# A change to a kernel

A Trainium2 kernel in raw Bass. Each change is traced through the code before it is run; then its result is given, and at the end why.

## The inputs

From the reference program:

~~~python
D_MODEL = 1024
BATCH = 1
SEQ = 256
DEPTH = 1
CHUNK = 64
D_MIX = 2 * D_MODEL
SSD_WIDTH = D_MIX // 2
SSD_HEAD_DIM = 64
SSD_HEADS = SSD_WIDTH // SSD_HEAD_DIM
SSD_GROUPS = 2
SSD_HPG = SSD_HEADS // SSD_GROUPS
SSD_STATE = 128
SSD_CONV = 4
SSD_CONV_CH = SSD_WIDTH + 2 * SSD_GROUPS * SSD_STATE
SC_WIDTH = D_MIX - SSD_WIDTH
SC_GROUP_DIM = 64
SC_GROUPS = SC_WIDTH // SC_GROUP_DIM
SC_CONV = 3
IN_COLS = SSD_WIDTH + SSD_CONV_CH + SSD_HEADS + 3 * SC_WIDTH
N_EXPERT_GROUPS = 4
EXPERTS_PER_GROUP = 8
N_EXPERTS = N_EXPERT_GROUPS * EXPERTS_PER_GROUP
TOP_K_IN_GROUP = 2
D_FF_EXPERT = D_MODEL // 2
EXPERT_BLOCK = 128
EPS = 1e-6
DEPTH_2 = 4
N_MIXERS = 3
N_FOX_LAYERS = (DEPTH_2 + 2) // 3
N_GLA_LAYERS = (DEPTH_2 + 1) // 3
N_GDN_LAYERS = DEPTH_2 // 3
RMS_EPS = 1e-6
FOX_HEADS = 8
FOX_HEAD_DIM = D_MODEL // FOX_HEADS
FOX_WIDTH = FOX_HEADS * FOX_HEAD_DIM
FOX_BLOCK = 128
FOX_FGATE_BIAS = 3.0
FOX_IN_DIM = 4 * FOX_WIDTH + FOX_HEADS
GLA_HEADS = 4
GLA_RANK = 16
def setup_inputs(seed=0):
    out = dict(first_inputs(seed))
    for name, value in second_inputs(seed + 1).items():
        if name != "x":
            out[name + "_2"] = value
    return out
def setup_inputs(seed=0):
    import zlib
    import numpy as np
    out = dict(_drawn_inputs(seed))
    spreads = {}
    factors = {'fox_q_gain_2': 8.0, 'fox_k_gain_2': 8.0, 'gla_o_gain_2': 4.555, 'gdn_o_gain_2': 5.685}
    for name, (base, spread) in spreads.items():
        noise = np.random.default_rng([zlib.crc32(name.encode()), seed]).standard_normal(out[name].shape)
        drawn = base * np.exp(spread * noise) if base else spread * noise
        out[name] = jnp.asarray(drawn.astype(out[name].dtype))
    for name, factor in factors.items():
        out[name] = (out[name] * factor).astype(out[name].dtype)
    return out
~~~

## The kernel

This version passes the check below. Parts that the changes do not touch are left out, as marked.

~~~python
from contextlib import ExitStack
import concourse.bass as bass
from concourse import mybir
F32 = mybir.dt.float32
F32R = mybir.dt.float32r
I32 = mybir.dt.int32
ALU = mybir.AluOpType
ACT = mybir.ActivationFunctionType
AX = mybir.AxisListType
P = 128
T = 256
NT = T // P
D = 1024
# ... lines 14 to 19 left out
UNITS = 4
UNIT = SLOT // UNITS
PARTS = 3
# ... lines 23 to 35 left out
VEC_A = [("ssd_conv_w", 48), ("ssd_conv_b", 12), ("ssd_norm", 8), ("sc_conv_w", 24), ("sc_norm", 8),
         ("norm_mix", 8), ("norm_ffn", 8), ("fox_q_gain", 2), ("fox_k_gain", 2), ("gla_o_gain", 2),
         ("gla_b_gate", 4), ("gdn_o_gain", 1)]
VEC_B = [("norm_w", 32), ("gdn_conv_w", 64)]
NA = sum(n for _, n in VEC_A)
NB = sum(n for _, n in VEC_B)
VCOL = {}
for _tab, _start in ((VEC_A, 0), (VEC_B, P)):
    for _name, _n in _tab:
        VCOL[_name] = _start
        _start += _n
LAYERS = ["ssd", "fox0", "gla", "gdn", "fox1"]
KINDS = {"ssd": ["channels"] * 11,
         "fox0": ["channels"] * 4 + ["tokens"] * 2 + ["channels"] * 2,
         "gla": ["channels"] * 2 + ["tokens"] * 2 + ["channels"] * 2,
         "gdn": ["channels"] * 6}
KINDS["fox1"] = KINDS["fox0"]
PROJ_BLOCKS = {_l: len(KINDS[_l]) for _l in LAYERS}
PROJ_BASE, _n = {}, 0
for _l in LAYERS:
    PROJ_BASE[_l] = _n
    _n += 2 * PROJ_BLOCKS[_l]
OUT_GROUPS = {_l: 2 if _l == "ssd" else 1 for _l in LAYERS}
UNIT_BASE, PAIR_BASE, _n, _m = {}, {}, 0, 0
for _l in LAYERS:
    UNIT_BASE[_l] = _n
    UNIT_BASE[_l + "_out"] = _n + UNITS * PROJ_BLOCKS[_l]
    _n += UNITS * (PROJ_BLOCKS[_l] + 2 * OUT_GROUPS[_l])
    PAIR_BASE[_l] = _m
    _m += 4 * OUT_GROUPS[_l]
RING_BASE, _n = {}, 0
for _l in LAYERS:
    RING_BASE[_l] = _n
    _n += PROJ_BLOCKS[_l]
    RING_BASE[_l + "_out"] = _n
    _n += 2 * OUT_GROUPS[_l]
    if _l == "ssd":
        RING_BASE["moe"] = _n
        _n += NQ * MOE_STEPS
ROWN = {}
_n = 0
for _name, _tiles in (("sc", 8), ("ssd", 8), ("fox0", 16), ("gla", 8), ("gdn_qk", 8), ("gdn_o", 8), ("fox1", 16)):
    ROWN[_name] = (len(ROWN), _n, _tiles)
    _n += _tiles
SOFT_USE = {"ssd": 1, "fox0": 2, "gdn": 3, "fox1": 4}
ROW_USE = {"ssd": 1, "fox0": 2, "gdn": 3, "fox1": 4}
SHARE = {"ssd": 4, "gla": 2}
SPREAD_BASE, SPREAD_END, _n = {}, [], 0
for _name in ROWN:
    SPREAD_BASE[_name] = _n
    _, _before, _tiles = ROWN[_name]
    for _i in range(_tiles // 2 // SHARE.get(_name, 1)):
# ... lines 88 to 93 stand in the diff
SQS = ["ssd", "moe", "final", "fox0", "gla", "gdn", "fox1"]
HALVED = ("moe", "gla", "gdn", "fox1")
SQ_BEFORE, _n = {}, 0
# ... lines 97 to 99 left out
def build(nc, x_in, norm_mix, w_in, ssd_conv_w, ssd_conv_b, dt_bias, a_log, d_skip, ssd_norm, sc_conv_w,
          sc_norm, w_out, norm_ffn, w_router_group, w_router_expert, w_gate, w_up, w_down, final_norm,
          norm_w, fox_w_in, fox_b_f, fox_q_gain, fox_k_gain, fox_w_out, gla_w_in, gla_w_gate_up, gla_b_gate,
          gla_o_gain, gla_w_out, gdn_w_in, gdn_conv_w, gdn_a_log, gdn_dt_bias, gdn_o_gain, gdn_w_out, out):
    ctx = ExitStack()
    with ctx:
# ... lines 106 to 114 left out
        w_h, w_l = sb("w_h", [P, PARTS, UNIT], F32R), sb("w_l", [P, PARTS, UNIT], F32R)
        cm = sb("cm", [P, 44, T])
        vtm = sb("vtm", [P, NT, D])
# ... lines 118 to 146 left out
        cmf = cm[:].rearrange("p a b -> p (a b)")
# ... lines 148 to 231 left out
        def unit_of(u):
            for l in LAYERS:
                i, m = (u - UNIT_BASE[l]) // UNITS, (u - UNIT_BASE[l]) % UNITS
                if 0 <= i < PROJ_BLOCKS[l] + 2 * OUT_GROUPS[l]:
                    n = RING_BASE[l] + i
                    w = ring[:, n % SLOTS, :].rearrange("p (c n) -> p c n", n=BLK)
                    if i < PROJ_BLOCKS[l] and KINDS[l][i] == "channels":
                        return n, w[:, :, m * P:(m + 1) * P], P
                    return n, w[:, 2 * m:2 * m + 2, :], BLK
        def part(x, u, width):
            return x[:, u % PARTS, :].rearrange("p (c n) -> p c n", n=width)
        def bank_units(layer, b):
            if KINDS[layer][b // 2] == "channels":
                return UNIT_BASE[layer] + 2 * b + 2
            return UNIT_BASE[layer] + UNITS * (b // 2 + 1)
# ... lines 247 to 271 left out
        def _(sp):
# ... lines 273 to 288 left out
            def load_small(loads, done):
                for dst, src in loads:
                    sp.dma_start(dst, src, allow_slow_non_contiguous=True).then_inc(done, 16)
            for t in range(NT):
                sp.dma_start(x_res[:, t, :], x_in[0, t * P:(t + 1) * P, :]).then_inc(s["x_loaded"], 16)
            def put(n, halves):
# ... lines 295 to 297 left out
                for dst, src in halves:
                    sp.dma_start(dst, src).then_inc(ready[i], 16)
# ... lines 300 to 303 left out
            for l in LAYERS:
# ... lines 305 to 311 left out
                for i in range(2 * groups):
                    g = groups - 1 - i // 2
                    put_block(RING_BASE[l + "_out"] + i, wo_of[l][g * D:(g + 1) * D, :], BLK * (i % 2))
                if l == "ssd":
# ... lines 316 to 318 left out
                    with sp.Fori(1, NQ) as q:
                        for j in range(MOE_STEPS):
# ... lines 321 to 323 left out
                            for dst, src in moe_halves(i, q, j):
                                sp.dma_start(dst, src).then_inc(ready[i], 16)
                    sp.wait_ge(s["rt_passes"], 1)
                    passes = sp.value_load(count_i[0:1, 0:1], min_val=1, max_val=T // CAP)
                    with sp.If(passes > 1):
                        sp.wait_ge(s["ring_used"], NQ * MOE_STEPS)
                        with sp.Fori(1, passes) as p:
                            with sp.Fori(0, NQ) as q:
                                for j in range(MOE_STEPS):
                                    for dst, src in moe_halves(0, q, j):
                                        sp.dma_start(dst, src).then_inc(ov_ready, 16)
                                    sp.wait_ge(ov_used, (p - 1) * (NQ * MOE_STEPS) + q * MOE_STEPS + (j + 1))
                                    sp.sem_inc(s["sp_turn"], 1)
            for k in range(4):
                n, t = k // 2, k % 2
                sp.wait_ge(s["x_ready"], X_BEFORE["end"] - 3 + k)
# ... lines 340 to 343 left out
        def _(pool):
# ... lines 345 to 368 left out
            select(earlier[:], ALU.is_ge, 0.0, -1, [[1, 8], [-1, 8]], 0)
            select(negmask[:, 1, :], ALU.is_ge, -1e30, 0, [[-1, P]], 1)
# ... lines 371 to 381 stand in the diff
            def link(ins):
                n_link[0] += 1
# ... lines 384 to 387 left out
            srcs = {"ssd_conv_w": ssd_conv_w, "ssd_conv_b": ssd_conv_b, "ssd_norm": ssd_norm, "sc_conv_w": sc_conv_w,
                    "sc_norm": sc_norm, "norm_mix": norm_mix, "norm_ffn": norm_ffn, "fox_q_gain": fox_q_gain,
                    "fox_k_gain": fox_k_gain, "gla_o_gain": gla_o_gain, "gla_b_gate": gla_b_gate,
                    "gdn_o_gain": gdn_o_gain, "norm_w": norm_w, "gdn_conv_w": gdn_conv_w}
            for tab, dst in zip((VEC_A, VEC_B), staged):
                at = 0
                for name, k in tab:
                    src = srcs[name]
                    flat = src.rearrange("a b c -> (a b c)") if len(src.shape) == 3 else src.rearrange("a b -> (a b)")
# ... lines 397 to 408 left out
            def high(end):
                for u in range(n_high[0], end):
                    n, w, width = unit_of(u)
                    act.wait_ge(ready[n % SLOTS], slot_value(n))
                    if u >= PARTS:
                        act.wait_ge(s["unit_done"], u - PARTS + 1)
                    af(part(w_h, u, width), w, ACT.Copy).then_inc(s["high_ready"], 1)
                n_high[0] = max(n_high[0], end)
            def layer_start(name):
                if name == "ssd":
                    act.wait_ge(s["x_loaded"], 16 * NT)
                    square_sum(name)
                elif name == "fox0":
                    for t in range(NT):
                        act.wait_ge(s["gained"], t + 1)
                        af(sqf[:, t * D:(t + 1) * D], vtm[:, t, :], ACT.Square, accum_out=ss[:, 8 + t:9 + t]).then_inc(s["ss_ready"], 1)
                else:
                    half_sum(name, 0)
                    if name != "moe":
                        high(UNIT_BASE[name] + 2)
                    half_sum(name, 1)
                if name not in ("ssd", "moe"):
                    high(UNIT_BASE[name] + 3)
            def out_high(name, pair, src, n=1):
                k = 2 * (pair % 4)
                if pair >= 4:
                    act.wait_ge(s["unit_done"], UNIT_BASE[name + "_out"] + UNITS + pair % 4 + 1)
                af(hnT_h[:, k:k + 2 * n, :], src, ACT.Copy).then_inc(s["out_high"], n)
            def norm_copies(u, col, split=True):
                for b in (0, 2):
                    act.wait_ge(s["turned"], 4 * u + b + 1)
# ... lines 440 to 446 left out
            def copy_bank(layer, b, dst, scale=1.0):
                g = PROJ_BASE[layer] + b
                done = bank_units(layer, b)
                high(min(done + PARTS, UNIT_BASE[layer + "_out"] + PARTS))
                act.wait_ge(s["unit_done"], done)
                af(dst, bank[g % 4][:], ACT.Copy, scale=scale).then_inc(s["proj_copied"], 1)
            def own_copies(layer, banks):
                act.wait_ge(s["proj_copied"], PROJ_BASE[layer] + banks)
            def squares(name, k, src):
                _, before, _ = ROWN[name]
# ... lines 457 to 459 left out
                af(sq[:, g % 2].rearrange("p a b -> p (a b)"), src, ACT.Square).then_inc(s["sq_ready"], 1)
            def silu_z(li, z0, summed):
                act.wait_ge(s["sq_summed"], summed)
                for b in (0, 1):
                    af(sq[:, b].rearrange("p a b -> p (a b)"), cmf[:, (z0 + 4 * b) * T:(z0 + 4 * b + 4) * T],
                       ACT.Tanh).then_inc(s["z_tanh"], 1)
            def softplus_row(k, src, dst, parts):
                act.wait_ge(s["row_arg"], k)
                link(af(dst[0:parts], src[0:parts], ACT.Exp, scale=-1.0))
                af(dst[0:parts], dst[0:parts], ACT.Ln, bias=1.0).then_inc(s["row_ln"], 1)
            layer_start("ssd")
            act.wait_ge(s["small_loaded"], 16 * N_EARLY)
            af(ncols[0:16, 0:1], cols[0:16, 0:1], ACT.Exp)
            af(ncols[0:8, 1:2], cols[0:8, 4:5], ACT.Exp).then_inc(s["cols_ready"], 1)
            act.wait_ge(s["vec_ready"], 1)
# ... lines 475 to 490 stand in the diff
            own_copies("ssd", 22)
            silu_z(0, 0, 2)
            act.wait_ge(s["spread_used"], 4)
            out_high("ssd", 0, tiles(36, 8), 4)
# ... lines 495 to 506 left out
            for k in range(2):
                act.wait_ge(s["ssd_yready"], k + 1)
                act.wait_ge(s["z_ready"], 2)
                if k == 0:
                    high(UNIT_BASE["ssd_out"] + UNITS)
                squares("ssd", k, cmf[:, (8 + 4 * k) * T:(12 + 4 * k) * T])
            high(UNIT_BASE["ssd_out"] + 2 * UNITS + PARTS)
            for b in range(4):
                act.wait_ge(s["spread_used"], 4 + b + 1)
                out_high("ssd", 4 + b, tiles(8 + 2 * b, 2))
            high(UNIT_BASE["ssd_out"] + 4 * UNITS)
# ... lines 518 to 520 left out
            norm_copies(1, VCOL["norm_ffn"], False)
            act.wait_ge(s["rt_arg"], 1)
            for t in range(NT):
                af(r_eg[:, t, :], r_lg[:, t, 0:NG], ACT.Exp, bias=r_n[:, t, 0:1], accum_out=r_gs[:, t, :])
                x = af(r_ex[:, t, :], r_es[:, t, :], ACT.Exp, bias=r_n[:, t, 1:2])
            x.then_inc(s["rt_exp"], 1)
            def act_quad(it, used, base):
                act.wait_ge(used, base + STEPS_UP)
                af(m_tanh, bank[0][:], ACT.Tanh, scale=0.5).then_inc(s["moe_tanh"], 1)
# ... lines 530 to 548 left out
            def fox(occ, li, name):
                u = NORMS.index(name)
# ... lines 551 to 558 left out
                for b in range(4):
                    copy_bank(name, 8 + b, vtm[:, b % 2, (b // 2) * BLK:(b // 2 + 1) * BLK])
# ... lines 561 to 564 left out
                def exponentials(h):
                    act.wait_ge(s["fox_l"], occ * FOX_H + h + 1)
                    for t, (a, b) in enumerate(((0, P), (P, 3 * P))):
                        i = af(f_p[h % 2][:, a:b], f_l[h % 2][:, a:b], ACT.Exp, bias=f_n[:, h % 2, t:t + 1],
# ... lines 569 to 582 left out
                high(UNIT_BASE[name + "_out"] + 2 * UNITS)
            def gla():
                layer_start("gla")
                norm_copies(NORMS.index("gla"), VCOL["norm_w"] + 8)
                for b in range(4):
                    copy_bank("gla", b, cmf[:, 2 * b * T:(2 * b + 2) * T])
                    if b == 2:
                        act.wait_ge(s["gla_arg"], 1)
                        link(af(tf(20, 4), tf(20, 4), ACT.Exp, scale=-1.0))
                        af(tf(20, 4), tf(20, 4), ACT.Ln, bias=1.0).then_inc(s["gla_ln"], 1)
                for b in range(4):
                    copy_bank("gla", 4 + b, vtm[:, b % 2, (b // 2) * BLK:(b // 2 + 1) * BLK])
                    if b:
                        act.wait_ge(s["gla_dec"], 1)
                        dst, src, scale = ((20, 16, 1.0), (24, 16, -1.0), (28, 28, 1.0))[b - 1]
                        af(tf(dst, 4), tf(src, 4), ACT.Exp, scale=scale / 16).then_inc(s["gla_exp"], 1)
                for b in range(4):
                    copy_bank("gla", 8 + b, cmf[:, (8 + 2 * b) * T:(10 + 2 * b) * T], 0.5)
                own_copies("gla", 12)
# ... lines 602 to 607 left out
                for k in range(2):
                    act.wait_ge(s["gla_oc"], 2 * k + 2)
                    squares("gla", k, tf(32 + 4 * k, 4))
                for b in range(4):
                    act.wait_ge(s["spread_used"], ROWN["gla"][1] // 2 + b + 1)
                    out_high("gla", b, tiles(8 + 2 * b, 2))
                high(UNIT_BASE["gla_out"] + 2 * UNITS)
            def gdn():
                layer_start("gdn")
                norm_copies(NORMS.index("gdn"), VCOL["norm_w"] + 16)
                softplus_row(SOFT_USE["gdn"], rows[:, 1, :], rows[:, 2, :], 8)
                act.wait_ge(s["gdn_row_free"], 1)
# ... lines 620 to 627 stand in the diff
                            act.wait_ge(s["gdn_conv_done"], k)
                            squares("gdn_qk", k - 1, tf(4 * (k - 1), 4))
                own_copies("gdn", 12)
# ... lines 631 to 656 left out
                for b in range(4):
                    act.wait_ge(s["spread_used"], ROWN["gdn_o"][1] // 2 + b + 1)
                    out_high("gdn", b, tiles(16 + 2 * b, 2))
                high(UNIT_BASE["gdn_out"] + 2 * UNITS)
            fox(0, 1, "fox0")
            gla()
            gdn()
            fox(1, 4, "fox1")
        @block.vector
        def _(dve):
# ... lines 667 to 672 left out
            def inverse_root(dst, x, t, done=None):
                link(v.tensor_scalar(dst.bitcast(I32), x.bitcast(I32), -0.5, RSQRT_SEED, ALU.mult, ALU.add))
                for k in range(3):
# ... lines 676 to 678 left out
                    if k == 2 and done is not None:
                        i.then_inc(done[0], 1)
                        dve.wait_ge(done[0], done[1])
                    else:
                        link(i)
            def token_scale(name):
# ... lines 685 to 695 left out
                    link(v.scalar_tensor_tensor(out=ss[:, 2:4], in0=ss[:, 0:2], scalar=1.0 / D, in1=ss[:, 10:12],
                                                op0=ALU.mult, op1=ALU.add))
                else:
# ... lines 699 to 704 stand in the diff
                v.tensor_tensor(hnT_l[:, k:k + 2 * n, :], src, hnT_h[:, k:k + 2 * n, :].bitcast(F32),
                                ALU.subtract).then_inc(s["out_low"], n)
            def moe_norm(col):
                u = NORMS.index("moe")
                for b, src in ((1, 7), (3, 0)):
                    dve.wait_ge(s["turned"], 4 * u + b + 1)
                    for j in (0, 1):
                        i = v.tensor_scalar(hnT[:, 2 * b + j, :], b2(src)[:, j, :],
# ... lines 713 to 718 left out
            def norm(name, col):
                u = NORMS.index(name)
                token_scale(name)
                for t in range(NT):
                    src = vtm if name == "fox0" else x_res
                    v.tensor_scalar(hn[:, t, :], src[:, t, :], ss[:, 4 + t:5 + t], None,
                                    ALU.mult).then_inc(s["xn_ready"], 1)
                for b in (1, 3):
                    dve.wait_ge(s["turned"], 4 * u + b + 1)
# ... lines 728 to 731 left out
                    w = SPLIT_NORMS.index(name)
# ... lines 733 to 737 left out
                    v.tensor_tensor(hnT_l[:, c, :], hnT[:, c, :], hnT_h[:, c, :].bitcast(F32),
                                    ALU.subtract).then_inc(s["hnT_split"], 1)
# ... lines 740 to 745 left out
            def rownorm(name, R, scale, use, split=None, roots=True):
                if roots:
                    row_roots(name, R, scale)
                _, before, n = ROWN[name]
# ... lines 750 to 762 left out
            def add_projection(li):
                done = UNIT_BASE[LAYERS[li] + "_out"] + 2 * UNITS * (OUT_GROUPS[LAYERS[li]] - 1)
                following = ["moe", "gla", "gdn", "fox1", None][li]
                for k in range(4):
                    n, t = k // 2, k % 2
# ... lines 768 to 773 stand in the diff
            def silu_z(li, z0):
                for b in (0, 1):
                    dve.wait_ge(s["z_tanh"], 2 * li + b + 1)
                    z = tf(z0 + 4 * b, 4)
# ... lines 778 to 784 stand in the diff
                    for i in range(n):
                        w = vec[:, weights + stride * tap + i:weights + stride * tap + i + 1]
                        if d == 0 and bias is None:
                            x = v.tensor_scalar(dst[i], src[i], w, None, ALU.mult)
                        elif d == 0:
                            x = v.tensor_scalar(dst[i], src[i], w, vec[:, bias + i:bias + i + 1], ALU.mult, ALU.add)
                        else:
                            x = v.scalar_tensor_tensor(out=dst[i][:, d:T], in0=src[i][:, 0:T - d], scalar=w,
# ... lines 793 to 802 stand in the diff
                                       op0=ALU.add, op1=ALU.mult).then_inc(done[0], 1)
                dve.wait_ge(*done)
# ... lines 805 to 810 left out
            norm("ssd", VCOL["norm_mix"])
# ... lines 812 to 814 left out
            def softplus_args(k, R, src, bias, sign):
                link(v.tensor_scalar(rows[0:R, 0], src, bias, sign, ALU.add, ALU.mult))
                v.scalar_tensor_tensor(out=rows[0:R, 1], in0=rows[0:R, 0], scalar=-1.0, in1=rows[0:R, 0],
                                       op0=ALU.mult, op1=ALU.max).then_inc(s["row_arg"], 1)
                dve.wait_ge(s["row_ln"], k)
# ... lines 820 to 825 stand in the diff
            softplus_tail(16, rows[0:16, 3])
            link(v.tensor_scalar(rows[0:16, 1], rows[0:16, 3], ncols[0:16, 0:1], None, ALU.mult))
            for c in range(NT):
# ... lines 829 to 853 stand in the diff
                dve.wait_ge(s["ssd_xt_done"], k + 1)
                dst = xdt[:, c, hf * BLK:(hf + 1) * BLK].rearrange("p (h d) -> p h d", d=64)
# ... lines 856 to 863 left out
            v.tensor_tensor(tok[:, 4, :], bank[3][:, 2 * P:2 * P + 16], tok[:, 0, :], ALU.subtract).then_inc(s["ssd_dte_arg"], 1)
# ... lines 865 to 872 left out
            out_low("ssd", 0, tiles(36, 8), 4)
# ... lines 874 to 877 left out
            for i in range(8):
# ... lines 879 to 884 left out
                for j in range(4):
                    h = 4 * hq + j
                    x = v.tensor_scalar(m[:, j * P:(j + 1) * P], b4(i % 2)[:, j, :], tok[:, c, h:h + 1], 0.0,
                                        ALU.subtract, ALU.min)
# ... lines 889 to 892 left out
                if c == 1:
                    ce = hnTf[:, 1024 + (i % 2) * 512:1536 + (i % 2) * 512].rearrange("p (a b) -> p a b", b=P)
                    v.tensor_tensor(ce, ce, cm[:, 18 + g, P:T].unsqueeze(1).to_broadcast([P, 4, P]), ALU.mult)
                v.tensor_tensor(m4, m4, gm, ALU.mult).then_inc(s["ssd_m"], 1)
            for k in range(2):
                dve.wait_ge(s["ssd_y"], 4 + 2 * k + 2)
                for i in range(4 * k, 4 * k + 4):
                    x = v.scalar_tensor_tensor(out=cm[:, 8 + i, :], in0=cm[:, 8 + i, :], scalar=dsk[:, i:i + 1],
                                               in1=b2(2 + i // 2)[:, i % 2, :], op0=ALU.mult, op1=ALU.add)
# ... lines 902 to 907 stand in the diff
            rownorm("ssd", 2, 1.0 / BLK, ssd_out, ("ssd", 4, 8))
            add_projection(0)
            moe_norm(VCOL["norm_ffn"])
# ... lines 911 to 962 left out
            def gathered(g):
                dve.wait_ge(s["moe_gath"], g + 1)
                for half in (0, 1):
                    gain = vec[:, VCOL["norm_ffn"] + 4 * half:VCOL["norm_ffn"] + 4 * half + 4]
# ... lines 967 to 1016 left out
            for t in range(NT):
                v.tensor_tensor(vtm[:, t, :], x_res[:, t, :], tf(40, 4), ALU.mult).then_inc(s["gained"], 1)
            token_scale("final")
            dve.wait_ge(s["gained"], NT)
            for t in range(NT):
                v.tensor_scalar(x_res[:, t, :], vtm[:, t, :], ss[:, 4 + t:5 + t], None, ALU.mult).then_inc(s["x_ready"], 1)
# ... lines 1023 to 1033 stand in the diff
                    gain = VCOL["fox_q_gain"] + occ if i < 8 else VCOL["fox_k_gain"] + occ
                    if i < 8:
                        return v.scalar_tensor_tensor(out=cm[:, i, :], in0=spread, scalar=qgain[:, 0:1], in1=cm[:, i, :],
                                                      op0=ALU.mult, op1=ALU.mult)
                    return v.scalar_tensor_tensor(out=cm[:, i, :], in0=spread, scalar=vec[:, gain:gain + 1], in1=cm[:, i, :],
# ... lines 1039 to 1046 stand in the diff
                    src = bank[f_banks[h % 3]]
                    v.scalar_tensor_tensor(out=f_l[h % 2][:, 0:P], in0=src[:, 0:P], scalar=tok[:, 5, h:h + 1],
                                           in1=negmask[:, 1, :], op0=ALU.add, op1=ALU.add)
                    link(v.scalar_tensor_tensor(out=f_l[h % 2][:, P:3 * P], in0=src[:, P:3 * P],
# ... lines 1051 to 1057 left out
                for h in range(FOX_H + 1):
# ... lines 1059 to 1065 left out
                    if h >= 1:
                        dve.wait_ge(s["fox_o"], k)
                        z = cm[:, 16 + h - 1, :]
# ... lines 1069 to 1073 left out
                out_low(name, 3, tiles(22, 2))
                add_projection(li)
            def ones_free(R, n):
# ... lines 1077 to 1084 stand in the diff
                                        vec[:, VCOL["gla_b_gate"] + h:VCOL["gla_b_gate"] + h + 1], -1.0, ALU.add, ALU.mult)
# ... lines 1086 to 1107 stand in the diff
                for k in (0, 1):
                    x = v.tensor_tensor(tiles(24 + 2 * k, 2, P), b4(k), upper64[:].unsqueeze(1).to_broadcast([P, 4, P]),
                                        ALU.mult)
# ... lines 1111 to 1130 left out
                def out(i, spread):
                    gain = VCOL["gla_o_gain"] + i % 2
                    return v.scalar_tensor_tensor(out=cm[:, 8 + i, :], in0=spread, scalar=vec[:, gain:gain + 1],
                                                  in1=cm[:, 8 + i, :], op0=ALU.mult, op1=ALU.mult)
                rownorm("gla", GLA_H, 1.0 / GLA_DV, out, ("gla", 0, 8))
# ... lines 1136 to 1141 stand in the diff
                v.tensor_scalar(rows[0:8, 1], rows[0:8, 3], ncols[0:8, 1:2], None, ALU.mult).then_inc(s["gdn_row_free"], 1)
                dve.wait_ge(s["gdn_row_free"], 1)
                for c in range(NT):
                    x = v.tensor_tensor_scan(rows[0:8, 2, c * P:(c + 1) * P], ones[0:8, :], rows[0:8, 1, c * P:(c + 1) * P],
                                             0.0, ALU.mult, ALU.add)
                dve.wait_ge(s["gdn_beta_exp"], 1)
# ... lines 1148 to 1155 stand in the diff
                dve.wait_ge(s["col_ready"], 2)
                v.tensor_scalar(tok[:, 6:8, 0:8], tok[:, 2:4, 0:8], -1.0, None, ALU.mult)
# ... lines 1158 to 1163 stand in the diff
                def qk_out(i, spread):
                    return v.scalar_tensor_tensor(out=cm[:, i, :], in0=spread, scalar=float(P) ** -0.5 if i < 4 else 1.0,
                                                  in1=cm[:, i, :], op0=ALU.mult, op1=ALU.mult)
# ... lines 1167 to 1169 left out
                for k in range(4):
                    c, hf = k // 2, k % 2
                    dve.wait_ge(s["gdn_xt"], k + 1)
                    v.tensor_tensor(vtm[:, c, hf * BLK:(hf + 1) * BLK].rearrange("p (h d) -> p h d", h=4), b4(k % 2),
# ... lines 1174 to 1185 left out
                for c in range(NT):
                    for hf in (0, 1):
# ... lines 1188 to 1191 left out
                        for j in range(4):
                            col = tok[:, c, 4 * hf + j:4 * hf + j + 1]
                            v.tensor_scalar(g_dt[hf][:, j * P:(j + 1) * P], b4(b[0])[:, j, :], col, 0.0, ALU.subtract, ALU.min)
                            x = v.tensor_scalar(g_d[hf][:, j * P:(j + 1) * P], b4(b[0])[:, j, :], col, 0.0,
                                                ALU.subtract, ALU.max)
# ... lines 1197 to 1255 left out
        def _(pe):
            mm, tr = nc.tensor.matmul, nc.tensor.transpose
            def norm(name):
                u = NORMS.index(name)
                for t in range(NT):
                    pe.wait_ge(s["xn_ready"], NT * u + t + 1)
                    for k in range(4):
                        x = tr(b2(6 + k // 2)[:, k % 2, t * P:(t + 1) * P], hn[:, t, k * P:(k + 1) * P], ident[:])
                        if t == NT - 1 and k % 2:
                            x.then_inc(s["turned"], 1)
                for b in (2, 3):
# ... lines 1267 to 1271 left out
                    x.then_inc(s["turned"], 1)
# ... lines 1273 to 1276 left out
            def split_ready(name):
                pe.wait_ge(s["hnT_split"], 2 * SPLIT_NORMS.index(name) + 2)
# ... lines 1279 to 1288 left out
            def project(name, first, end):
                for i in range(first, end):
                    kind = KINDS[name][i]
                    for m in range(UNITS):
                        u, g = UNIT_BASE[name] + UNITS * i + m, PROJ_BASE[name] + 2 * i
                        if m == 0 and g >= 4:
                            pe.wait_ge(s["proj_copied"], g - 3)
                        if m == (2 if kind == "channels" else 0) and g >= 4:
                            pe.wait_ge(s["proj_copied"], g - 2)
                        pe.wait_ge(s["low_ready"], u + 1)
# ... lines 1299 to 1311 left out
            def sum_squares(name, R, pick, batches=None):
                _, before, n = ROWN[name]
# ... lines 1314 to 1324 left out
            def spread(name, R, pick):
                r, _, n = ROWN[name]
# ... lines 1327 to 1340 left out
            def out_projection(name, groups=None):
                for g in (range(OUT_GROUPS[name]) if groups is None else groups):
                    for n in (0, 1):
                        if name == "ssd" and g == 0 and n == 1:
                            pe.wait_ge(s["ssd_yready"], 1)
                        for m in range(UNITS):
# ... lines 1347 to 1349 left out
                            pe.wait_ge(s["low_ready"], u + 1)
# ... lines 1351 to 1360 left out
            tr(bank[5][:, 0:NA], cm[0:NA, 0, 0:P], ident[0:NA, 0:NA]).then_inc(s["vec_turned"], 1)
            tr(bank[5][:, P:P + NB], cm[0:NB, 1, 0:P], ident[0:NB, 0:NB]).then_inc(s["vec_turned"], 1)
# ... lines 1363 to 1376 left out
            pe.wait_ge(s["ssd_conv_done"], 3)
            pe.wait_ge(s["proj_copied"], 22)
# ... lines 1379 to 1432 left out
            for t in range(NT):
                pe.wait_ge(s["x_ready"], X_BEFORE["moe"] - 1 + t)
                for k in range(KD):
                    b = [6, 7, 4, 0][k // 2]
                    x = tr(b2(b)[:, k % 2, t * P:(t + 1) * P], x_res[:, t, k * P:(k + 1) * P], ident[:])
                    if t == NT - 1 and k % 2:
                        x.then_inc(s["turned"], 1)
# ... lines 1440 to 1522 left out
            def fox(occ, li, name):
# ... lines 1524 to 1535 left out
                pe.wait_ge(s["proj_copied"], PROJ_BASE[name] + 16)
# ... lines 1537 to 1567 left out
            def gla():
# ... lines 1569 to 1578 left out
                pe.wait_ge(s["proj_copied"], PROJ_BASE["gla"] + 12)
# ... lines 1580 to 1618 left out
            def gdn():
# ... lines 1620 to 1635 left out
                pe.wait_ge(s["gdn_conv_done"], 4)
                pe.wait_ge(s["proj_copied"], PROJ_BASE["gdn"] + 12)
# ... lines 1638 to 1750 left out
~~~

## The check

Each version is built for the chip and then run in the instruction-level simulator with its race detector on. The run must end, and the outputs must be finite and agree with the reference within bounds. A version can fail by a data race, a semaphore race, a deadlock, NaN or inf, wrong values, a read of memory that it has not written, or a refusal by the build. The simulator fills memory that was never written with NaN and refuses most reads of bytes that still belong to an earlier tile.

## Change 1, to the kernel above

~~~diff
--- before.py
+++ after.py
@@ -88,6 +88,8 @@
         SPREAD_END.append(_before // 2 + (_i + 1) * SHARE.get(_name, 1))
         _n += 1
 SUM_BANK = 4
+SSD_TANH_AFTER = (4, 7, 10)
+GDN_TANH_AFTER = (4, 6, 8, 10)
 X_BEFORE = {"moe": 4, "fox0": 6, "gla": 10, "gdn": 14, "fox1": 18, "end": 22}
 NORMS = ["ssd", "moe", "fox0", "gla", "gdn", "fox1"]
 SPLIT_NORMS = [_n for _n in NORMS if _n != "moe"]
@@ -371,11 +373,6 @@
             select(upper64[:], ALU.is_ge, 0.0, 0, [[1, P]], -1)
             select(upper64[:, 64:P], ALU.is_ge, 0.0, -64, [[0, 64]], 1)
             pool.sem_inc(s["consts_ready"], 1)
-            for u in range(UNIT_BASE[LAYERS[-1] + "_out"] + 2 * UNITS * OUT_GROUPS[LAYERS[-1]]):
-                _, w, width = unit_of(u)
-                pool.wait_ge(s["high_ready"], u + 1)
-                nc.gpsimd.tensor_tensor(part(w_l, u, width), w, part(w_h, u, width).bitcast(F32),
-                                        ALU.subtract).then_inc(s["low_ready"], 1)
         @block.scalar
         def _(act):
             n_link = [0]
@@ -475,16 +472,18 @@
             norm_copies(0, VCOL["norm_mix"])
             high(PARTS)
             softplus_row(1, rows[:, 1, :], rows[:, 2, :], 16)
+            def ssd_tanh(b):
+                if b in SSD_TANH_AFTER:
+                    act.wait_ge(s["lin_ready"], SSD_TANH_AFTER.index(b) + 1)
+                    af(vtm[:, 1, :], vtm[:, 0, :], ACT.Tanh).then_inc(s["tanh_ready"], 1)
             for b in range(6):
                 copy_bank("ssd", b, cmf[:, (8 + 2 * b) * T:(10 + 2 * b) * T])
+                ssd_tanh(b)
             dst = [28 + 2 * i for i in range(4)] + [36 + 2 * i for i in range(4)] + [20 + 2 * i for i in range(4)] + \
                   [2 * i for i in range(4)]
             for b in range(16):
                 copy_bank("ssd", 6 + b, cmf[:, dst[b] * T:(dst[b] + 2) * T], 0.5 if b >= 12 else 1.0)
-                if b in (0, 3, 6):
-                    k = b // 3
-                    act.wait_ge(s["lin_ready"], k + 1)
-                    af(vtm[:, 1, :], vtm[:, 0, :], ACT.Tanh).then_inc(s["tanh_ready"], 1)
+                ssd_tanh(6 + b)
             for k in range(2):
                 act.wait_ge(s["ssd_conv_done"], 3 + k + 1)
                 squares("sc", k, cmf[:, (36 + 4 * k) * T:(40 + 4 * k) * T])
@@ -620,8 +619,8 @@
                 af(rows[0:8, 0], bank[5][0:8, T:2 * T], ACT.Exp, scale=-1.0).then_inc(s["gdn_beta_exp"], 1)
                 for b in range(12):
                     copy_bank("gdn", b, tf(2 * b, 2), 0.5 if b >= 8 else 1.0)
-                    if b in (4, 6, 8, 10):
-                        k = (b - 4) // 2
+                    if b in GDN_TANH_AFTER:
+                        k = GDN_TANH_AFTER.index(b)
                         act.wait_ge(s["lin_ready"], 3 + k + 1)
                         af(vtm[:, 1, :], vtm[:, 0, :], ACT.Tanh).then_inc(s["tanh_ready"], 1)
                         if 1 <= k <= 2:
@@ -699,6 +698,18 @@
                     dve.wait_ge(s["ss_ready"], SQ_BEFORE[name] + 2)
                     link(v.tensor_scalar(ss[:, 2:4], ss[:, 0:2], 1.0 / D, EPS, ALU.mult, ALU.add))
                 inverse_root(ss[:, 4:6], ss[:, 2:4], ss[:, 6:8])
+            n_low = [0]
+            def low(end):
+                for u in range(n_low[0], end):
+                    _, w, width = unit_of(u)
+                    dve.wait_ge(s["high_ready"], u + 1)
+                    v.tensor_tensor(part(w_l, u, width), w, part(w_h, u, width).bitcast(F32),
+                                    ALU.subtract).then_inc(s["low_ready"], 1)
+                n_low[0] = max(n_low[0], end)
+            def copied(layer, banks):
+                done = bank_units(layer, banks - 1)
+                low(min(done + PARTS, UNIT_BASE[layer + "_out"] + PARTS))
+                dve.wait_ge(s["proj_copied"], PROJ_BASE[layer] + banks)
             def out_low(name, pair, src, n=1):
                 k = 2 * (pair % 4)
                 dve.wait_ge(s["out_high"], PAIR_BASE[name] + pair + n)
@@ -768,6 +779,7 @@
                     if k == 2 and following:
                         dve.wait_ge(s["ss_ready"], SQ_BEFORE[following] + 2)
                         link(v.tensor_scalar(ss[:, 10:12], ss[:, 8:10], 1.0 / D, EPS, ALU.mult, ALU.add))
+                    low(done + UNITS * (n + 1))
                     dve.wait_ge(s["unit_done"], done + UNITS * (n + 1))
                     dst = x_res[:, t, n * BLK:(n + 1) * BLK]
                     v.tensor_tensor(dst, bank[t + 2 * n][:], dst, ALU.add).then_inc(s["x_ready"], 1)
@@ -778,7 +790,7 @@
                     v.scalar_tensor_tensor(out=z, in0=sq[:, b].rearrange("p a b -> p (a b)"), scalar=1.0, in1=z,
                                            op0=ALU.add, op1=ALU.mult).then_inc(s["z_ready"], 1)
                 dve.wait_ge(s["z_ready"], 2 * li + 2)
-            def conv(src, dst, weights, stride, taps, bias=None):
+            def conv(src, dst, weights, stride, taps, bias=None, units=0):
                 n = len(src)
                 for d in range(taps):
                     tap = taps - 1 - d
@@ -793,10 +805,12 @@
                                                        in1=dst[i][:, d:T], op0=ALU.mult, op1=ALU.add)
                     if d < taps - 1:
                         link(x)
+                        low(min(n_low[0] + 1, units))
                 return x
-            def conv_silu(k, t0, weights, stride, bias, done):
+            def conv_silu(k, t0, weights, stride, bias, done, units, turned):
                 lin = [vtm[:, 0, i * T:(i + 1) * T] for i in range(4)]
-                conv([cm[:, t0 + i, :] for i in range(4)], lin, weights, stride, 4, bias).then_inc(s["lin_ready"], 1)
+                conv([cm[:, t0 + i, :] for i in range(4)], lin, weights, stride, 4, bias, units).then_inc(s["lin_ready"], 1)
+                low(turned)
                 dve.wait_ge(s["lin_ready"], k + 1)
                 dve.wait_ge(s["tanh_ready"], k + 1)
                 v.scalar_tensor_tensor(out=tf(t0, 4), in0=vtm[:, 1, :], scalar=1.0, in1=vtm[:, 0, :],
@@ -820,6 +834,7 @@
             def softplus_tail(R, dst):
                 link(v.scalar_tensor_tensor(out=dst, in0=rows[0:R, 0], scalar=0.0, in1=rows[0:R, 2],
                                             op0=ALU.max, op1=ALU.add))
+            low(PARTS)
             dve.wait_ge(s["small_done"], 1)
             dve.wait_ge(s["consts_ready"], 1)
             softplus_args(1, 16, bank[5][0:16, 0:T], cols[0:16, 1:2], 1.0)
@@ -829,25 +844,28 @@
                 x = v.tensor_tensor_scan(rows[0:16, 2, c * P:(c + 1) * P], ones[0:16, :], rows[0:16, 1, c * P:(c + 1) * P],
                                          0.0, ALU.mult, ALU.add)
             x.then_inc(s["row_ready"], 1)
+            for k in range(3):
+                copied("ssd", 2 * k + 2)
+                turned = bank_units("ssd", SSD_TANH_AFTER[k]) + PARTS
+                conv_silu(k, 8 + 4 * k, VCOL["ssd_conv_w"] + 4 * k, 12, VCOL["ssd_conv_b"] + 4 * k,
+                          (s["ssd_conv_done"], k + 1), turned, turned)
             dve.wait_ge(s["row_turned"], 1)
             v.tensor_copy(tok[:, 0:4, :], bank[5][:, T:T + 64].rearrange("p (a b) -> p a b", a=4)).then_inc(s["col_ready"], 1)
             dve.wait_ge(s["col_ready"], 1)
-            for k in range(3):
-                dve.wait_ge(s["proj_copied"], 2 * k + 2)
-                conv_silu(k, 8 + 4 * k, VCOL["ssd_conv_w"] + 4 * k, 12, VCOL["ssd_conv_b"] + 4 * k,
-                          (s["ssd_conv_done"], k + 1))
             for k in range(2):
-                dve.wait_ge(s["proj_copied"], 10 + 2 * k + 2)
+                copied("ssd", 10 + 2 * k + 2)
                 link(v.tensor_tensor(tf(28 + 4 * k, 4), tf(28 + 4 * k, 4), tf(36 + 4 * k, 4), ALU.mult))
-                dve.wait_ge(s["proj_copied"], 14 + 2 * k + 2)
                 link(conv([cm[:, 28 + 4 * k + i, :] for i in range(4)], [cm[:, 36 + 4 * k + i, :] for i in range(4)],
-                          VCOL["sc_conv_w"] + 4 * k, 8, 3))
+                          VCOL["sc_conv_w"] + 4 * k, 8, 3, None, bank_units("ssd", 10 + 2 * k + 1) + PARTS))
+            for k in range(2):
+                copied("ssd", 14 + 2 * k + 2)
                 v.tensor_tensor(tf(36 + 4 * k, 4), tf(36 + 4 * k, 4), tf(20 + 4 * k, 4),
                                 ALU.mult).then_inc(s["ssd_conv_done"], 1)
                 dve.wait_ge(s["ssd_conv_done"], 3 + k + 1)
             def sc_out(i, spread):
                 return v.scalar_tensor_tensor(out=cm[:, 36 + i, :], in0=spread, scalar=vec[:, VCOL["sc_norm"] + i:VCOL["sc_norm"] + i + 1],
                                               in1=cm[:, 36 + i, :], op0=ALU.mult, op1=ALU.mult)
+            low(UNIT_BASE["ssd_out"] + PARTS)
             xdt = vtm
             for k in range(4):
                 c, hf = k // 2, k % 2
@@ -902,6 +920,7 @@
                 link(x)
                 v.tensor_tensor(tf(8 + 4 * k, 4), tf(8 + 4 * k, 4), tf(4 * k, 4), ALU.mult).then_inc(s["ssd_yready"], 1)
                 dve.wait_ge(s["ssd_yready"], k + 1)
+                low(UNIT_BASE["ssd_out"] + (UNITS if k == 0 else 2 * UNITS + PARTS))
             def ssd_out(i, spread):
                 return v.scalar_tensor_tensor(out=cm[:, 8 + i, :], in0=spread, scalar=vec[:, VCOL["ssd_norm"] + i:VCOL["ssd_norm"] + i + 1],
                                               in1=cm[:, 8 + i, :], op0=ALU.mult, op1=ALU.mult)
@@ -1023,11 +1042,13 @@
             dve.wait_ge(s["x_ready"], X_BEFORE["fox0"])
             def fox(occ, li, name):
                 norm(name, VCOL["norm_w"] + 8 * (0 if occ == 0 else 3))
+                low(UNIT_BASE[name] + PARTS)
                 dve.wait_ge(s["small_done"], li + 1)
                 softplus_args(SOFT_USE[name], FOX_H, bank[5][0:FOX_H, 0:T], cols[0:FOX_H, 2 + occ:3 + occ], -1.0)
                 softplus_tail(FOX_H, rows[0:FOX_H, 1])
                 link(v.tensor_tensor_scan(rows[0:FOX_H, 3], ones[0:FOX_H, 0:1].to_broadcast([FOX_H, T]), rows[0:FOX_H, 1], 0.0, ALU.mult, ALU.subtract))
                 v.tensor_scalar(rows[0:FOX_H, 2], rows[0:FOX_H, 3], -1.0, None, ALU.mult).then_inc(s["row_ready"], 1)
+                low(UNIT_BASE[name] + 2 * UNITS + PARTS)
                 dve.wait_ge(s["row_turned"], ROW_USE[name])
                 link(v.tensor_copy(tok[:, 5:7, 0:FOX_H], bank[5][:, T:T + 16].rearrange("p (a b) -> p a b", a=2)))
                 def qk_out(i, spread):
@@ -1039,8 +1060,10 @@
                                                   op0=ALU.mult, op1=ALU.mult)
                 qcol = VCOL["fox_q_gain"] + occ
                 link(v.tensor_scalar(qgain[:, 0:1], vec[:, qcol:qcol + 1], float(P) ** -0.5, None, ALU.mult))
+                low(UNIT_BASE[name] + 7 * UNITS + PARTS)
                 rownorm(name, 16, 1.0 / P, qk_out)
                 dve.sem_inc(s["qk_ready"], 1)
+                low(UNIT_BASE[name + "_out"] + PARTS)
                 silu_z(li, 16)
                 def logits(h):
                     dve.wait_ge(s["fox_s"], occ * FOX_H + h + 1)
@@ -1077,8 +1100,10 @@
                 return ones[0:R, 0:1].to_broadcast([R, n])
             def gla():
                 norm("gla", VCOL["norm_w"] + 8)
+                low(UNIT_BASE["gla"] + PARTS)
                 dve.wait_ge(s["small_done"], 3)
                 v.tensor_copy(rows[0:16, 0], bank[5][0:16, 0:T]).then_inc(s["gla_low"], 1)
+                low(UNIT_BASE["gla"] + UNITS + PARTS)
                 dve.wait_ge(s["gla_gate"], 1)
                 for h in range(GLA_H):
                     x = v.tensor_scalar(cm[:, 16 + h, :], b2(4 + h // 2)[:, h % 2, :],
@@ -1086,22 +1111,27 @@
                 link(x)
                 v.scalar_tensor_tensor(out=tf(20, 4), in0=tf(16, 4), scalar=-1.0, in1=tf(16, 4), op0=ALU.mult,
                                        op1=ALU.max).then_inc(s["gla_arg"], 1)
+                low(bank_units("gla", 2) + PARTS)
                 dve.wait_ge(s["gla_ln"], 1)
                 link(v.scalar_tensor_tensor(out=tf(20, 4), in0=tf(16, 4), scalar=0.0, in1=tf(20, 4), op0=ALU.max,
                                             op1=ALU.add))
                 for k in range(GLA_H * T // GLA_CH):
+                    if k % 4 == 3:
+                        low(min(n_low[0] + 1, bank_units("gla", 4) + PARTS))
                     x = v.tensor_tensor_scan(tf(16, 4)[:, k * 64:(k + 1) * 64], ones[:, 0:64], tf(20, 4)[:, k * 64:(k + 1) * 64],
                                              0.0, ALU.mult, ALU.subtract)
                 link(x)
                 cum = tiles(16, 4, 64)
                 v.tensor_tensor(tiles(28, 4, 64), cum[:, :, 63:64].to_broadcast([P, 16, 64]), cum,
                                 ALU.subtract).then_inc(s["gla_dec"], 1)
+                low(bank_units("gla", 7) + PARTS)
                 dve.wait_ge(s["gla_exp"], 3)
                 dve.wait_ge(s["proj_copied"], PROJ_BASE["gla"] + 4)
                 v.scalar_tensor_tensor(out=tf(0, 4), in0=tf(0, 4), scalar=float(GLA_DK) ** -0.5, in1=tf(20, 4),
                                        op0=ALU.mult, op1=ALU.mult)
                 link(v.tensor_tensor(tf(28, 4), tf(4, 4), tf(28, 4), ALU.mult))
                 v.tensor_tensor(tf(4, 4), tf(4, 4), tf(24, 4), ALU.mult).then_inc(s["gla_qk"], 1)
+                low(UNIT_BASE["gla_out"] + PARTS)
                 silu_z(2, 8)
                 dve.wait_ge(s["gla_qk"], 1)
                 dve.wait_ge(s["gla_at"], 1)
@@ -1136,6 +1166,7 @@
                 add_projection(2)
             def gdn():
                 norm("gdn", VCOL["norm_w"] + 16)
+                low(UNIT_BASE["gdn"] + PARTS)
                 dve.wait_ge(s["small_done"], 4)
                 softplus_args(SOFT_USE["gdn"], 8, bank[5][0:8, 0:T], cols[0:8, 5:6], 1.0)
                 softplus_tail(8, rows[0:8, 3])
@@ -1148,8 +1179,9 @@
                 link(v.tensor_scalar(rows[0:8, 0], rows[0:8, 0], 1.0, None, ALU.add))
                 v.reciprocal(rows[0:8, 0], rows[0:8, 0]).then_inc(s["row_ready"], 1)
                 def gdn_conv(k):
-                    dve.wait_ge(s["proj_copied"], PROJ_BASE["gdn"] + 2 * k + 2)
-                    conv_silu(3 + k, 4 * k, VCOL["gdn_conv_w"] + 4 * k, 16, None, (s["gdn_conv_done"], k + 1))
+                    copied("gdn", 2 * k + 2)
+                    turned = bank_units("gdn", GDN_TANH_AFTER[k]) + PARTS
+                    conv_silu(3 + k, 4 * k, VCOL["gdn_conv_w"] + 4 * k, 16, None, (s["gdn_conv_done"], k + 1), turned, turned)
                 gdn_conv(0)
                 dve.wait_ge(s["row_turned"], ROW_USE["gdn"])
                 v.tensor_copy(tok[:, 0:4, 0:8], bank[5][:, T:T + 32].rearrange("p (a b) -> p a b", a=4)).then_inc(s["col_ready"], 1)
@@ -1158,6 +1190,7 @@
                 v.tensor_copy(tok[:, 5, 0:8], tok[:, 1, 0:8])
                 for k in (1, 2, 3):
                     gdn_conv(k)
+                low(UNIT_BASE["gdn_out"] + PARTS)
                 dve.wait_ge(s["gdn_last"], 1)
                 v.tensor_tensor(tok[:, 4, 0:8], bank[5][:, T + 32:T + 40], tok[:, 0, 0:8],
                                 ALU.subtract).then_inc(s["gdn_col_arg"], 1)
~~~

### Trace

1. Hunks in order.
 - New tables `SSD_TANH_AFTER`, `GDN_TANH_AFTER`.
 - Pool's loop writing `w_l` and incrementing `low_ready` is removed.
 - ACT: the ssd tanh moves from after banks 6, 9, 12 to after 4, 7, 10. gdn keeps 4, 6, 8, 10.
 - DVE gains `low(end)` and `copied`.
 - `add_projection`, `conv`, `conv_silu` call `low`. In ssd the `tok` copy moves behind the three convolutions, and the sc loop splits in two.
 - fox, gla, gdn get `low(...)` calls.

2. Operands and memory. `part(w_l, u, width)` is written from `w` and `w_h` by a DVE subtract, all in SBUF with 128 partitions, the form `out_low` already uses. The Trainium skill's SBUF page lets VectorE read and write SBUF. No space is added.

3. Does `w_l` slot u%3 get overwritten while PE reads unit u-3? `low` waits `high_ready` u+1, and ACT increments that only after `unit_done` u-2. The ring data is covered too, because ACT waited on `ready` first. `low_ready` now has one incrementing engine, DVE. The slot order holds.

4. The new danger is a cycle, since DVE both makes lows and waits for ACT. Unit u needs low u+1; high u+1 needs `unit_done` u-2. ssd start: ACT runs `high(3)` before `softplus_row`, and DVE runs `low(3)` before `softplus_args`. Closed.

5. ssd convolutions, UNIT_BASE 0, `bank_units` = 2b+2.
 - k=0: `copied("ssd", 2)` makes low 7. ACT reaches `high(7)` at bank 1. The three non-final taps make 8, 9, 10. ACT at bank 4 runs `high(13)`, whose u=12 wants `unit_done` 10, and the copy wants 10. Low 10 exists before `lin_ready` 1, so ACT reaches tanh. `low(13)` finds high 13 done before that tanh.
 - k=1: taps make 14, 15, 16. ACT at bank 7 needs `unit_done` 16. Exact again. `low(19)` follows.
 - k=2: taps make 20, 21, 22. ACT at bank 10 needs 22, and `low(25)` is served. The count is tight but right on each trip.

6. Is `vtm` safe with earlier tanh? ACT's next tanh waits for the next `lin_ready`, behind DVE's `dve.wait_ge(*done)`. Convolution k reads banks 2k and 2k+1, and `copied("ssd", 2k+2)` covers them.

7. sc loop. Destinations: banks 6–9 to tiles 28–35, 10–13 to 36–43, 14–17 to 20–27. k=0 multiplies tiles 28–31 by 36–39, banks 6, 7, 10, 11, covered by 12. k=1 needs up to bank 13, covered by 14. The gate tiles 20–27 are covered by 16 and 18. Dropping the wait before the conv loses nothing, because the conv touches only 28–43. Lows run 27, 31, 35, 39, then 47; ACT's bank 21 needs `unit_done` 44, with no tanh wait left.

8. Moved `row_turned` wait: `row_ready` is incremented before the convolutions and 25 lows are out by then. In the earlier text ACT stopped after bank 6 until the first conv, which itself stood behind `row_turned`. PE's `proj_copied` waits then stopped it inside block 5 (g=10, m=2 wants 8). PE's turn therefore lies at or before unit 20, under 25. Whether PE waits `col_ready` mid-projection is in lines left out.

9. ssd output. `low(48)` after `ssd_yready` 1: ACT's `high(48)` waits the same value, `z_ready` 2 and `unit_done` 45. Low 47 already exists. `low(55)` after the second `ssd_yready`: ACT gives it after `squares`, needing `unit_done` 52, whose lows come first within the same call. PE's g=0, n=1 wait asks only `ssd_yready` 1. PE would have to finish group 0 before the ssd spread; that order is left out.

10. `add_projection`: k=0 `low(done+4)`, k=2 `low(done+8)`. ACT's next-layer `high(base+2)` stands after `half_sum(name, 0)`, so DVE's `ss_ready` +2 wait is met before ACT needs `unit_done` base-2. DVE then makes the lows. No cycle.

11. fox. Low base+3 after norm, +11 before `row_turned`, +31 before `rownorm`, out+3 before `silu_z`. High +31 comes at bank 13, where u=30 needs `unit_done` 28, and each needed low is earlier in the same call. PE's turn point and sum order (1524–1535) are not printed; the bounds allow 2 and 7 finished blocks.

12. gla.
 - Low +7 before `gla_gate`; ACT at bank 2 needs `unit_done` 6 before it waits `gla_arg`. Good.
 - Low +9 meets `high(9)` at bank 2.
 - Scans at k=3, 7, 11, 15 make 10, 11, 12, 13. ACT at bank 5 (tokens, `bank_units` +12) needs 12 before it waits `gla_dec`. Satisfied.
 - Low +19 needs `unit_done` 16, then `gla_exp` 3 can come, since banks 6 and 7 need 16.
 - Low out+3 = +27 meets bank 11's `high(27)`. The earlier text also needed all z banks at `silu_z`.

13. gdn. k=0: lows 7, then 8, 9, 10; bank 4 needs 10. k=1: 14, 15, 16 against 14. k=2: 18, 19, 20 against 18. k=3: 22, 23, 24 against 22. Turned values 13, 17, 21, 25 match the highs at banks 4, 6, 8, 10. ACT's `squares` waits `gdn_conv_done` k, already complete. `row_turned` has 13 lows, three whole blocks; PE's turn place is left out.

14. `link` placement: in `conv` the `low` follows `link(x)`, and in the gla scan loop `x` is rebound before the final `link(x)`. VectorE is strict FIFO on the skill's PSUM page, so same-queue order is kept. The default `units=0` adds nothing.

15. Weighing. No race or wrong value follows from the printed lines. The riskiest new access is DVE's write of `w_l` inside `conv` while ACT waits at a tanh; `low(min(n_low[0] + 1, units))`, three times per convolution, supplies the units ACT needs. The remaining risk is deadlock through PE's unprinted order, at gdn's turn above all. The forecast is a pass.

Verdict before the run: it passes the check (chance of passing: 86 in 100).

### Result

The version deadlocked.

~~~text
DeadlockException: Deadlock detected!
simulate(): machine quiescent with 50 timeline(s) still parked — deadlock:
  core 0 I-10471: parked on SemWait { wait: SyncWait { sync_type: semaphore, id: 96, ant_name: Some("barrier_Pool_Activation_PE_DVE_SP_gather"), wait_mode: sem_ge_imm, wait_value: Some(4), wait_reg: None }, receive_overhead_ns: 8 }
  core 0 I-124: parked on SemWait { wait: SyncWait { sync_type: semaphore, id: 129, ant_name: Some("low_ready"), wait_mode: sem_ge_imm, wait_value: Some(60), wait_reg: None }, receive_overhead_ns: 0 }
  core 0 I-2417: parked on SemWait { wait: SyncWait { sync_type: semaphore, id: 118, ant_name: Some("ss_ready"), wait_mode: sem_ge_imm, wait_value: Some(4), wait_reg: None }, receive_overhead_ns: 7 }
  core 0 I-5692: parked on SemWait { wait: SyncWait { sync_type: semaphore, id: 129, ant_name: Some("low_ready"), wait_mode: sem_ge_imm, wait_value: Some(57), wait_reg: None }, receive_overhead_ns: 29 }
[cut]
~~~

## Trying a fix

The message is cut. ssd has 60 units and done is 52 in add_projection(0). I-5692 wants low_ready 57, fitting PE's unit 56. I-2417 wants ss_ready 4, fitting DVE at k == 2 for "moe". I-124 wants low_ready 60, likely SP before reusing the ring.
DVE has made 56 lows. The inserted low(done + UNITS * (n + 1)), which would make 57 to 60, stands behind the ss_ready wait. ACT must first finish high(60), whose u=59 wants unit_done 57; only afterwards comes layer_start("moe"). PE cannot finish unit 56 without low 57. Step 10 overlooked this high.
The lows must precede the wait. Shortening high(60) would not serve fox, gla and gdn, where high(out + 2 * UNITS) closes the same ring; this shared place mends all.

~~~diff
--- before.py
+++ after.py
@@ -777,8 +777,8 @@
                 for k in range(4):
                     n, t = k // 2, k % 2
+                    low(done + UNITS * (n + 1))
                     if k == 2 and following:
                         dve.wait_ge(s["ss_ready"], SQ_BEFORE[following] + 2)
                         link(v.tensor_scalar(ss[:, 10:12], ss[:, 8:10], 1.0 / D, EPS, ALU.mult, ALU.add))
-                    low(done + UNITS * (n + 1))
                     dve.wait_ge(s["unit_done"], done + UNITS * (n + 1))
                     dst = x_res[:, t, n * BLK:(n + 1) * BLK]
~~~

At k=2 DVE now makes lows done+5 to done+8 first. The last needs high done+8, hence unit_done done+5, whose low comes earlier in the same call. ACT then reaches the half sum, whose x_ready values from k=0 and k=1 already exist. No count or space changes. The first deadlock may have hidden another in fox, gla or gdn, where PE's turn and gate places are left out; the printed bounds leave room. Chance of passing: 85 in 100.

The patched version passed the check.

The run confirms that making the lows before the `ss_ready` wait ends the deadlock; the patched version was not run on a chip. The patch cures the fault and keeps the change, giving up only having the `ss[:, 10:12]` step ahead of those lows. "only afterwards comes layer_start("moe")" was a guess at left-out lines. So was the claim about the `x_ready` values that the half sum needs, since the body of `half_sum` is not printed. "fox, gla and gdn" is too wide: `fox1` has no `following`, so no ring there. No run tested those layers' rings alone.

## Why change 1 failed

The rule comes from the code: `low_ready` is now raised by DVE alone, in program order, so each DVE wait also holds back every later low. Before the change Pool ran that loop on its own stream, waiting only on `high_ready`, and went on while DVE stood still. A chip would hang too: the Trainium skill's page on debugging hangs names an unsatisfiable set of semaphore waits as a cause.

The trace in hindsight. The forecast was wrong at step 10. It said ACT's next-layer `high(base+2)` "stands after `half_sum(name, 0)`", so the `ss_ready` wait "is met". Only the high that follows the sum was considered. The one before it, `high(UNIT_BASE["ssd_out"] + 4 * UNITS)`, was never set against the lows already made, though step 9 had just done this sum for `high(48)` and `high(55)`. The order of the `ss_ready` wait and `low(...)` inside k = 2 is also printed in the diff.

The same pattern was missed for fox0, gla and gdn, which the failing run did not reach: each has a `high` to out + 8, whose last unit wants `unit_done` out + 5, while k = 0 leaves the lows at out + 4. The patched version makes the lows first in all of them.

Step 15 named PE's unprinted order as the remaining risk, but the cycle needs none of it, and the patched version passed with that order as it was. Step 8 gives a wrong reason for its bound. In the code before the change, ACT stopped after bank 6 had run only `high(17)`, so PE stopped at unit 17 for want of low 18, before it reached block 5. The turn still lies under the 25 lows, so this did no harm. The counts in steps 5, 7, 12 and 13 hold on a recount.

To carry over. When a producer loop that ran on its own engine is spread through an engine that also waits, check at each of that engine's waits that the units already supplied cover every demand its partner meets before the awaited increment, including calls at the end of the preceding layer.
